# A change to a kernel

A Trainium2 kernel in raw Bass. Each change is traced through the code before it is run; then its result is given, and at the end why.

## The inputs

From the reference program:

~~~python
D_MODEL = 1024
BATCH = 1
SEQ = 256
DEPTH = 1
MIX_WIDTH = D_MODEL
HEAD_DIM = 64
ATTN_WIDTH = MIX_WIDTH // 2
N_ATTN_HEADS = ATTN_WIDTH // HEAD_DIM
CONV_WIDTH = MIX_WIDTH - ATTN_WIDTH
CONV_GROUPS = 8
CONV_KERNEL = 31
MOBA_BLOCK = 256
MOBA_TOPK = 3
Q_CHUNK = 32
N_BUCKETS = 32
MAX_DISTANCE = 1024
FFN_HIDDEN = 2816
FFN_CONV = 3
EPS = 1e-6
NEG = -1e30
kernel_name = "hymba_moba_conformer_convffn_adaln"
_drawn_inputs = setup_inputs
def setup_inputs(seed: int = 0) -> dict:
    key = jax.random.key(seed)
    ks = jax.random.split(key, 20)
    D, F = D_MODEL, FFN_HIDDEN
    n_in = 3 * ATTN_WIDTH + 2 * CONV_WIDTH
    nrm = jax.random.normal
    f32 = jnp.float32
    return {
        "x": nrm(ks[0], (BATCH, SEQ, D), f32),
        "c": nrm(ks[1], (BATCH, D), f32),
        "rel_bias": 0.5 * nrm(ks[2], (N_ATTN_HEADS, N_BUCKETS), f32),
        "ada_w": 0.5 * D ** -0.5 * nrm(ks[3], (DEPTH, D, 6 * D), f32),
        "ada_b": 0.02 * nrm(ks[4], (DEPTH, 6 * D), f32),
        "norm1_g": 1.0 + 0.05 * nrm(ks[5], (DEPTH, D), f32),
        "w_in": D ** -0.5 * nrm(ks[6], (DEPTH, D, n_in), f32),
        "q_norm_g": 1.0 + 0.05 * nrm(ks[7], (DEPTH, HEAD_DIM), f32),
        "k_norm_g": 1.0 + 0.05 * nrm(ks[8], (DEPTH, HEAD_DIM), f32),
        "conv_dw_w": CONV_KERNEL ** -0.5 * nrm(ks[9], (DEPTH, CONV_KERNEL, CONV_WIDTH), f32),
        "conv_dw_b": 0.02 * nrm(ks[10], (DEPTH, CONV_WIDTH), f32),
        "conv_norm_g": 1.0 + 0.05 * nrm(ks[11], (DEPTH, CONV_WIDTH), f32),
        "conv_norm_b": 0.02 * nrm(ks[12], (DEPTH, CONV_WIDTH), f32),
        "w_out": MIX_WIDTH ** -0.5 * nrm(ks[13], (DEPTH, MIX_WIDTH, D), f32),
        "norm2_g": 1.0 + 0.05 * nrm(ks[14], (DEPTH, D), f32),
        "w_up": D ** -0.5 * nrm(ks[15], (DEPTH, D, 2 * F), f32),
        "ffn_dw_w": FFN_CONV ** -0.5 * nrm(ks[16], (DEPTH, FFN_CONV, 2 * F), f32),
        "ffn_dw_b": 0.02 * nrm(ks[17], (DEPTH, 2 * F), f32),
        "w_down": F ** -0.5 * nrm(ks[18], (DEPTH, F, D), f32),
    }
def setup_inputs(seed=0):
    import zlib
    import numpy as np
    out = dict(_drawn_inputs(seed))
    spreads = {}
    factors = {'rel_bias': 2.933,
     'ada_b': 2.775,
     'norm1_g': 6.585,
     'q_norm_g': 8.0,
     'k_norm_g': 8.0,
     'conv_dw_b': 8.0,
     'conv_norm_g': 7.189,
     'conv_norm_b': 29.733,
     'norm2_g': 3.757,
     'ffn_dw_b': 8.0}
    for name, (base, spread) in spreads.items():
        noise = np.random.default_rng([zlib.crc32(name.encode()), seed]).standard_normal(out[name].shape)
        drawn = base * np.exp(spread * noise) if base else spread * noise
        out[name] = __import__('jax').numpy.asarray(drawn.astype(out[name].dtype))
    for name, factor in factors.items():
        out[name] = (out[name] * factor).astype(out[name].dtype)
    return out
~~~

## The kernel

This version passes the check below. Parts that the changes do not touch are left out, as marked.

~~~python
import math
from contextlib import ExitStack
import numpy as np
import concourse.bass as bass
from concourse import mybir
D_MODEL, SEQ = 1024, 256
HEADS, HEAD_DIM = 8, 64
CONV_TAPS, FFN_TAPS = 31, 3
FFN_HIDDEN = 2816
N_BUCKETS, MAX_DISTANCE = 32, 1024
EPS, NEG = 1e-6, -1e30
P = 128
KT = D_MODEL // P
ST = SEQ // P
CT = D_MODEL // 2 // P
# ... lines 16 to 24 left out
ADA_AT_HEAD = (2, 2, 1)
# ... lines 26 to 30 left out
for _s in [("conv", j) for j in range(FIRST, CT)] + [("qk", j) for j in range(CT)] + [("v", 0), ("v", 1)]:
# ... lines 32 to 39 left out
SPLIT = [x for x in STREAM if x[0] != "ada"]
POOL_LOW = range(3, 10)
AT = {x: n for n, x in enumerate(STREAM)}
SP_AT = {x: m for m, x in enumerate(SPLIT)}
# ... lines 44 to 48 left out
for _name, _n in [("c", KT), ("norm1_g", KT), ("norm2_g", KT), ("sh1_b", KT), ("sc1_b", KT), ("sh2_b", KT),
                  ("sc2_b", KT), ("conv_w", CT * CONV_TAPS), ("conv_b", CT), ("gn_g", CT), ("gn_b", CT),
# ... lines 51 to 54 left out
TAPS = [(t, i) for p in (0, 2) for i in range(CONV_TAPS) for t in (p, p + 1)]
PAIR_TAPS = (len(TAPS) // 2, len(TAPS))
# ... lines 57 to 65 left out
def hymba_layer(nc, stream, x_t, x_rows, cols_in, ada_b_gates, rel_bias, out):
# ... lines 67 to 70 left out
    with ctx:
        def sb(name, shape, dt=f32):
            return ctx.enter_context(nc.sbuf_tensor(name, shape, dt))
        def sem(name):
            return ctx.enter_context(nc.semaphore(name))
        bank = [ctx.enter_context(nc.psum_tensor(f"bank{i}", [P, 512], f32)) for i in range(8)]
# ... lines 77 to 81 left out
        act_hi = sb("act_hi", [P, KT, SEQ], f32r)
        act_lo = sb("act_lo", [P, KT, SEQ], f32r)
        xr = sb("xr", [P, ST, D_MODEL])
        gate = sb("gate", [P, 2, D_MODEL])
# ... lines 86 to 93 left out
        ident = sb("ident", [P, P])
# ... lines 95 to 103 left out
        glu = sb("glu", [P, CT, SEQ + CONV_TAPS - 1])
        conv = sb("conv", [P, CT, SEQ])
# ... lines 106 to 108 left out
        qk = sb("qk", [P, CT, 2 * SEQ])
        qk_sq = gate[:, 0, :].rearrange("p (a b) -> p a b", a=2)
# ... lines 111 to 114 left out
        v = gate[:, 1, :].rearrange("p (t n) -> p t n", t=ST)
        prob = sb("prob", [P, 3, 384])
        prob_t = sb("prob_t", [P, 2, 384])
# ... lines 118 to 126 left out
        tmp = qk
# ... lines 128 to 133 left out
        eps = sb("eps", [P, 1])
        spare = sb("spare", [P, 2])
        raw_ready = [sem(f"raw_ready{i}") for i in range(RAW)]
        cols_ready, xt_left, xt_right, xr_ready = (sem(s) for s in ("cols_ready", "xt_left", "xt_right", "xr_ready"))
        gates_b_ready, table_ready = sem("gates_b_ready"), sem("table_ready")
        rows_filled, rows_stored, bias_ready = sem("rows_filled"), sem("rows_stored"), sem("bias_ready")
        norm1_copied, norm1_turned, norm1_read, norm1_scale = (
            sem(s) for s in ("norm1_copied", "norm1_turned", "norm1_read", "norm1_scale"))
        pool_step, ones_ready, consts_ready = sem("pool_step"), sem("ones_ready"), sem("consts_ready")
        ada_used, w_used = sem("ada_used"), sem("w_used")
        lo_rest = sem("lo_rest")
        hi_piece, lo_piece = sem("hi_piece"), sem("lo_piece")
# ... lines 146 to 152 stand in the diff
        sig_ready, glu_ready = sem("sig_ready"), sem("glu_ready")
        tap = sem("tap")
        qk_raw, qk_sq_ready, qk_ssq, qk_std, qk_inverted, qk_turned, qk_rs, qk_bc, qk_normed = (
            sem(s) for s in ("qk_raw", "qk_sq_ready", "qk_ssq", "qk_std", "qk_inverted", "qk_turned", "qk_rs", "qk_bc", "qk_normed"))
        v_ready, rinv_ready, xhat_ready, mixed = sem("v_ready"), sem("rinv_ready"), sem("xhat_ready"), sem("mixed")
        scores, biased, peaked, exped, inverted, normed, turned, turned_copied, attended, att_hi, att_lo = (
            sem(s) for s in ("scores", "biased", "peaked", "exped", "inverted", "normed", "turned", "turned_copied",
                             "attended", "att_hi", "att_lo"))
        gn_mean, gn_centred, gn_sq, gn_ssq, gn_std, gn_inverted, gn_turned, gn_rs, gn_bc, gn_scaled, gn_silu, mix_hi, mix_lo = (
            sem(s) for s in ("gn_mean", "gn_centred", "gn_sq", "gn_ssq", "gn_std", "gn_inverted", "gn_turned", "gn_rs", "gn_bc", "gn_scaled",
                             "gn_silu", "mix_hi", "mix_lo"))
        x2_part, x2_left, x2_right, x2_sq, x2_sq_last, x2_half, x2_std, x2_rs, x2_diag, x2_turned, xn2_full, xn2_hi, xn2_lo, xn2_lo_pool = (
            sem(s) for s in ("x2_part", "x2_left", "x2_right", "x2_sq", "x2_sq_last", "x2_half", "x2_std", "x2_rs", "x2_diag", "x2_turned",
                             "xn2_full", "xn2_hi", "xn2_lo", "xn2_lo_pool"))
        tap2, tap1, tap0, gated, hidden, hid_hi_ready, hid_lo_ready, down_done = (
            sem(s) for s in ("tap2", "tap1", "tap0", "gated", "hidden", "hid_hi_ready", "hid_lo_ready", "down_done"))
        out_part, out_ready, out_left, stored = sem("out_part"), sem("out_ready"), sem("out_left"), sem("stored")
        def col(name, i=0):
            a, _ = COLS[name]
            return cols[:, a + i:a + i + 1]
        def cols_of(name):
            a, n = COLS[name]
            return cols[:, a:a + n]
        def slot(kind, i):
            return raw[:, AT[kind, i] % RAW, :]
        def arrived(eng, kind, i):
            n = AT[kind, i]
            eng.wait_ge(raw_ready[n % RAW], 16 * (n // RAW + 1))
        def parts(m):
            return w_hi[:, m % PARTS, :], w_lo[:, m % PARTS, :]
        def conv_sum(j):
# ... lines 184 to 191 stand in the diff
        @block.sync
        def _(sp):
            sp.dma_start(xt[:, 0:KT // 2, :], x_t[:, 0:KT // 2, :]).then_inc(xt_left, 16)
            sp.dma_start(xt[:, KT // 2:, :], x_t[:, KT // 2:, :]).then_inc(xt_right, 16)
            sp.dma_start(cols[:, :], cols_in).then_inc(cols_ready, 16)
            for n, (kind, i) in enumerate(STREAM):
                if n >= RAW:
                    k0, i0 = STREAM[n - RAW]
                    if k0 == "ada":
                        sp.wait_ge(ada_used, i0 + 1)
                    else:
                        sp.wait_ge(lo_done, SP_AT[k0, i0] + 1)
                        if SP_AT[k0, i0] in POOL_LOW:
                            sp.wait_ge(lo_rest, POOL_LOW.index(SP_AT[k0, i0]) + 1)
# ... lines 206 to 221 left out
        def _(pool):
# ... lines 223 to 234 left out
            chained(nc.gpsimd.memset(ident[:, :], 0.0))
# ... lines 236 to 239 left out
            for half in range(2):
                rows = slice(64 * half, 64 * half + 64)
                chained(nc.gpsimd.memset(flat[rows, half:128:18], 1.0))
                chained(nc.gpsimd.memset(half_mean[rows, rows], 1.0 / 64))
            chained(nc.gpsimd.affine_select(out=ident[:, :], in_=ident[:, :], compare_op=ALU.not_equal, fill=1.0,
# ... lines 245 to 257 left out
            for k in range(POOL_LOWS):
# ... lines 259 to 262 left out
                nc.gpsimd.tensor_tensor(act_lo[:, k, :], xmod[:, k, :], act_hi[:, k, :].bitcast(f32),
# ... lines 264 to 267 left out
            for m in POOL_LOW:
                pool.wait_ge(hi_done, m + 1)
                arrived(pool, *SPLIT[m])
                pool.wait_ge(w_used, m - PARTS + 1)
                nc.gpsimd.tensor_tensor(w_lo[:, m % PARTS, POOL_FROM:], slot(*SPLIT[m])[:, POOL_FROM:],
                                        w_hi[:, m % PARTS, POOL_FROM:].bitcast(f32), ALU.subtract).then_inc(lo_rest, 1)
            for g in range(2):
                pool.wait_ge(gn_centred, g + 1)
                nc.gpsimd.tensor_tensor(xmod[:, 2 * g:2 * g + 2, :], conv[:, 2 * g:2 * g + 2, :],
                                        conv[:, 2 * g:2 * g + 2, :], ALU.mult).then_inc(gn_sq, 1)
            pool.wait_ge(xr_ready, 16)
            for t in range(ST):
                pool.wait_ge(x2_part, 2 * t + 1)
                nc.gpsimd.tensor_tensor(xr[:, t, 0:512], xr[:, t, 0:512], tmp[:, 2 * t, :], ALU.add).then_inc(x2_left, 1)
            for k in range(1, KT, 2):
                pool.wait_ge(xn2_hi, k + 1)
                nc.gpsimd.tensor_tensor(act_lo[:, k, :], xt[:, k, :], act_hi[:, k, :].bitcast(f32),
                                        ALU.subtract).then_inc(xn2_lo_pool, 1)
            pool.wait_ge(out_part, 2 * ST)
            nc.gpsimd.tensor_tensor(out_rows[:, 2 * ST - 1, 0:256], xr[:, ST - 1, 512:768], tmp[:, 1, 0:256],
                                    ALU.add).then_inc(out_left, 1)
        @block.scalar
        def _(act):
            def split_hi(m):
# ... lines 292 to 294 left out
                if m >= PARTS:
                    act.wait_ge(w_used, m - PARTS + 1)
                nc.scalar.activation(w_hi[:, m % PARTS, :], slot(*SPLIT[m]), ACT.Copy).then_inc(hi_done, 1)
# ... lines 298 to 304 left out
            def copy_rows(k):
                act.wait_ge(ada_used, k + 1)
                if k >= 2:
                    act.wait_ge(norm1_turned, k - 1)
                nc.scalar.activation(mod_rows[:, (k % 2) * 2 * P:(k % 2 + 1) * 2 * P], bank[2 + k % 2][:, 0:2 * P],
                                     ACT.Copy).then_inc(norm1_copied, 1)
# ... lines 311 to 313 left out
            def xn_high(k):
                act.wait_ge(xhat_ready, k + 1)
                act.wait_ge(norm1_scale, k + 1)
                nc.scalar.activation(act_hi[:, k, :], xt[:, k, :], ACT.Identity, scale=scale[:, 0, k:k + 1],
                                     bias=shift[:, 0, k:k + 1]).then_inc(xn_hi, 1)
            def split_hi_first(m):
                arrived(act, *SPLIT[m])
                nc.scalar.activation(w_hi[:, m, 0:PIECE], slot(*SPLIT[m])[:, 0:PIECE], ACT.Copy).then_inc(hi_piece, 1)
                nc.scalar.activation(w_hi[:, m, PIECE:], slot(*SPLIT[m])[:, PIECE:], ACT.Copy).then_inc(hi_done, 1)
# ... lines 323 to 332 left out
            def conv_gate(j):
                act.wait_ge(w_used, SP_AT["conv", j] + 1)
# ... lines 335 to 337 left out
            def qk_raw_out(j):
                act.wait_ge(w_used, SP_AT["qk", j] + 1)
                nc.scalar.activation(qk[:, j, :], bank[j % 2][:, :], ACT.Copy).then_inc(qk_raw, 1)
# ... lines 341 to 343 left out
            def after(m):
# ... lines 345 to 347 left out
                elif kind == "qk":
                    qk_raw_out(i)
                    if i == CT - 1:
                        act.wait_ge(qk_ssq, CT)
                        nc.scalar.activation(qk_stat[:, :], bank[6][:, 0:ST * 16], ACT.Sqrt, scale=1.0 / HEAD_DIM,
                                             bias=eps[:, :]).then_inc(qk_std, 1)
            for m in range(SP_AT["v", 1] + 1):
                if m >= 1:
                    after(m - 1)
                if 1 <= m <= SP_AT["v", 1] - 2:
                    split_hi(m + 2)
            def exps(h):
                for t, (a, b, _) in enumerate(ROWS):
                    n = 2 * h + t
                    act.wait_ge(peaked, h + 1)
                    nc.scalar.activation(prob[:, h % 3, a:b], prob[:, h % 3, a:b], ACT.Exp, bias=npeak[:, n:n + 1],
                                         accum_out=total[:, n:n + 1]).then_inc(exped, 1)
            def turn_copy(h):
                act.wait_ge(turned, h + 1)
                if h >= 2:
                    act.wait_ge(attended, h - 1)
# ... lines 369 to 375 stand in the diff
                                     bias=eps[:, :]).then_inc(gn_std, 1)
            def gn_swish():
                for j in range(CT):
                    act.wait_ge(gn_scaled, j + 1)
                    nc.scalar.activation(xmod[:, CT + j, :], conv[:, j, :], ACT.Silu, bias=col("gn_b", j)).then_inc(gn_silu, 1)
            nc.scalar.activation(half2[:, 0:1], eps[:, :], ACT.Exp)
            act.wait_ge(w_used, SP_AT["v", 1] + 1)
            for t in range(ST):
                nc.scalar.activation(v[:, t, :], bank[4 + t][:, :], ACT.Copy).then_inc(v_ready, 1)
            exps(0)
            for h in range(HEADS):
# ... lines 387 to 397 left out
            att_hi_part(CT - 1)
            nc.scalar.activation(half2[:, 0:1], eps[:, :], ACT.Sqrt)
            split_hi(SP_AT["up", 1])
# ... lines 401 to 421 left out
            for n in range(2):
                act.wait_ge(gate_bc, n + 3)
                nc.scalar.activation(gate[:, 1, n * 512:n * 512 + 512], bank[4 + n][:, :], ACT.Copy).then_inc(gate2_ready, 1)
# ... lines 425 to 428 left out
            split_hi(SP_AT["up", 2])
            def tap_two(t):
                act.wait_ge(w_used, SP_AT["up", t] + 1)
# ... lines 432 to 440 left out
            def hid_high(t):
                act.wait_ge(hidden, t + 1)
                if t >= 4:
                    act.wait_ge(w_used, SP_AT["down", t // 2 - 2] + 1)
                nc.scalar.activation(hid_hi[:, t % 4, :], hid[:, t % 2, :], ACT.Copy).then_inc(hid_hi_ready, 1)
            m0 = SP_AT["up", 0]
# ... lines 447 to 458 left out
        def _(dve):
            def split_lo(m):
# ... lines 461 to 464 left out
                if m >= PARTS:
                    dve.wait_ge(w_used, m - PARTS + 1)
# ... lines 467 to 470 left out
            nc.vector.tensor_tensor(xmod[:, KT // 2:, :], xt[:, KT // 2:, :], xt[:, KT // 2:, :], ALU.mult).then_inc(xsq_right, 1)
# ... lines 472 to 476 left out
            nc.vector.tensor_scalar(q_gain[:, :], col("q_g"), HEAD_DIM ** -0.5, None, ALU.mult)
# ... lines 478 to 485 left out
            def xn_low(k):
                dve.wait_ge(xn_full, k + 1)
                dve.wait_ge(xn_hi, k + 1)
                nc.vector.tensor_tensor(act_lo[:, k, :], xmod[:, k, :], act_hi[:, k, :].bitcast(f32),
                                        ALU.subtract).then_inc(xn_lo, 1)
            def norm1_columns(k):
                dve.wait_ge(norm1_turned, k + 1)
                columns = bank[6 + k % 2]
                nc.vector.tensor_tensor(shift[:, 0, k:k + 1], columns[:, 2 * k:2 * k + 1], col("sh1_b", k), ALU.add)
                nc.vector.tensor_tensor(scale[:, 0, k:k + 1], columns[:, 2 * k + 1:2 * k + 2], col("sc1_b", k),
                                        ALU.add).then_inc(norm1_read, 1)
                dve.wait_ge(norm1_read, k + 1)
                nc.vector.scalar_tensor_tensor(scale[:, 0, k:k + 1], scale[:, 0, k:k + 1], 1.0, col("norm1_g", k), ALU.add,
# ... lines 499 to 505 stand in the diff
                turned_rows = bank[4][:, :].rearrange("p (j q r) -> p q j r", j=4, q=4)
                nc.vector.tensor_tensor(shift[:, 1, :].rearrange("p (q j) -> p q j", q=2), turned_rows[:, 0:2, :, 0],
                                        cols_of("sh2_b").rearrange("p (q j) -> p q j", q=2), ALU.add)
                nc.vector.tensor_tensor(scale[:, 1, :].rearrange("p (q j) -> p q j", q=2), turned_rows[:, 2:4, :, 0],
                                        cols_of("sc2_b").rearrange("p (q j) -> p q j", q=2), ALU.add).then_inc(mod_cols_read, 1)
                dve.wait_ge(mod_cols_read, 1)
                nc.vector.scalar_tensor_tensor(scale[:, 1, :], scale[:, 1, :], 1.0, cols_of("norm2_g"), ALU.add,
                                               ALU.mult).then_inc(mod_cols_read, 1)
                dve.wait_ge(mod_cols_read, 2)
            for k in range(KT):
                nc.vector.tensor_tensor(xt[:, k, :], xt[:, k, :], rinv[:, :], ALU.mult).then_inc(xhat_ready, 1)
                norm1_columns(k)
                dve.wait_ge(xhat_ready, k + 1)
                nc.vector.tensor_scalar(xmod[:, k, :], xt[:, k, :], scale[:, 0, k:k + 1], shift[:, 0, k:k + 1],
                                        ALU.mult, ALU.add).then_inc(xn_full, 1)
# ... lines 521 to 524 left out
                elif k == 2:
                    split_lo_first(1)
                elif k == KT - 1:
                    split_lo(FIRST)
            done_taps, glus = [0], [0]
            def taps(n):
                for n_tap in range(done_taps[0], min(done_taps[0] + n, len(TAPS))):
                    j, i = TAPS[n_tap]
                    if glus[0] <= j:
                        return
                    w = col("conv_w", j * CONV_TAPS + i)
                    if i == 0:
                        dve.wait_ge(glu_ready, j + 1)
                        nc.vector.tensor_scalar(conv_sum(j), glu[:, j, 0:SEQ], w, col("conv_b", j), ALU.mult,
                                                ALU.add).then_inc(tap, 1)
                    else:
                        dve.wait_ge(tap, TAPS.index((j, i - 1)) + 1)
                        to = conv_sum(j) if i < CONV_TAPS - 1 else conv[:, j, :]
                        nc.vector.scalar_tensor_tensor(to, glu[:, j, i:i + SEQ], w, conv_sum(j),
                                                       ALU.mult, ALU.add).then_inc(tap, 1)
                    done_taps[0] = n_tap + 1
            def after(m):
                kind, j = SPLIT[m]
                if kind == "conv":
                    dve.wait_ge(sig_ready, j + 1)
                    nc.vector.tensor_tensor(glu[:, j, CONV_TAPS - 1:], bank[4 + j if j < FIRST else j % 2][:, SEQ:2 * SEQ],
                                            glu_gate[:, j % 2, :], ALU.mult).then_inc(glu_ready, 1)
                    glus[0] += 1
            dve.wait_ge(consts_ready, 1)
            for m in range(SP_AT["v", 0] + 1):
                if m >= 1:
# ... lines 556 to 563 stand in the diff
                both = conv[:, 2 * g:2 * g + 2, :].rearrange("p a b -> p (a b)")
                nc.vector.tensor_tensor(both, both, bank[GN_BANK[g]][:, :], ALU.subtract).then_inc(gn_centred, 1)
            def gn_scale():
                dve.wait_ge(gn_sq, 2)
                for j in range(CT):
                    dve.wait_ge(gn_bc, j // 2 + 1)
                    half = slice((j % 2) * SEQ, (j % 2) * SEQ + SEQ)
                    nc.vector.scalar_tensor_tensor(conv[:, j, :], conv[:, j, :], col("gn_g", j),
                                                   bank[GN_BANK[j // 2]][:, half], ALU.mult, ALU.mult).then_inc(gn_scaled, 1)
            def mix_parts():
                for j in range(CT):
                    dve.wait_ge(gn_silu, j + 1)
                    nc.vector.tensor_copy(act_hi[:, CT + j, :], xmod[:, CT + j, :]).then_inc(mix_hi, 1)
                for j in range(CT):
                    dve.wait_ge(mix_hi, j + 1)
                    nc.vector.tensor_tensor(act_lo[:, CT + j, :], xmod[:, CT + j, :], act_hi[:, CT + j, :].bitcast(f32),
                                            ALU.subtract).then_inc(mix_lo, 1)
            def qk_normalise(j):
                dve.wait_ge(qk_bc, j + 1)
                dve.wait_ge(qk_raw, j + 1)
                for part, gain in enumerate((q_gain[:, :], col("k_g"))):
                    cut = slice(part * SEQ, (part + 1) * SEQ)
                    nc.vector.scalar_tensor_tensor(qk[:, j, cut], qk[:, j, cut], gain, bank[j % 2][:, cut], ALU.mult,
                                                   ALU.mult).then_inc(qk_normed, 1)
            dve.wait_ge(qk_std, 1)
            nc.vector.reciprocal(qk_inv[:, :], qk_stat[:, :]).then_inc(qk_inverted, 1)
# ... lines 590 to 603 stand in the diff
                    dve.wait_ge(turned, h - 2)
                for t, (a, b, c) in enumerate(ROWS):
                    n = 2 * h + t
                    nc.vector.tensor_tensor_reduce(prob[:, h % 3, a:b], bank[h % 2][:, a:b], bias[:, h, SEQ - 1 - c::-1],
                                                   1.0, 2 * NEG, ALU.add, ALU.max, peak[:, n:n + 1]).then_inc(biased, 1)
                dve.wait_ge(biased, 2 * h + 2)
                nc.vector.tensor_scalar(npeak[:, 2 * h:2 * h + 2], peak[:, 2 * h:2 * h + 2], -1.0, None,
                                        ALU.mult).then_inc(peaked, 1)
            def normalise(h):
                dve.wait_ge(exped, 2 * h + 2)
                nc.vector.reciprocal(rtotal[:, 2 * h:2 * h + 2], total[:, 2 * h:2 * h + 2]).then_inc(inverted, 1)
                dve.wait_ge(inverted, h + 1)
                for t, (a, b, _) in enumerate(ROWS):
                    n = 2 * h + t
                    last = nc.vector.tensor_scalar(prob[:, h % 3, a:b], prob[:, h % 3, a:b], rtotal[:, n:n + 1], None,
                                                   ALU.mult)
# ... lines 620 to 626 stand in the diff
            add_bias(1)
            for h in range(HEADS):
                normalise(h)
                if h == 4:
# ... lines 631 to 639 stand in the diff
                if h == 2:
                    dve.wait_ge(gn_std, 1)
                    nc.vector.reciprocal(gn_inv[:, :], gn_stat[:, :]).then_inc(gn_inverted, 1)
                    mod_rows_out()
                elif h == 3:
                    dve.wait_ge(gn_turned, 1)
                    nc.vector.tensor_copy(gn_rstd[:, :], bank[6][0:8, SEQ:2 * SEQ]).then_inc(gn_rs, 1)
                    norm2_columns()
                elif h == 5:
                    mix_parts()
                if h % 2 == 0 and h >= 2:
                    att_lo_part(h // 2 - 1)
                if h in LOW_AT_HEAD:
                    split_lo(LOW_AT_HEAD[h])
            att_lo_part(CT - 1)
            dve.wait_ge(xr_ready, 16)
            def x2_diagonal(t):
                dve.wait_ge(x2_std, t + 1)
                nc.vector.reciprocal(rinv2[:, t:t + 1], rms2[:, t:t + 1]).then_inc(x2_rs, 1)
                dve.wait_ge(x2_rs, t + 1)
                nc.vector.tensor_scalar(diag[:, t, :], ident[:, :], rinv2[:, t:t + 1], None, ALU.mult).then_inc(x2_diag, 1)
# ... lines 661 to 667 stand in the diff
                if t == 1:
                    x2_diagonal(0)
                dve.wait_ge(x2_part, 2 * t + 2)
                nc.vector.tensor_tensor(xr[:, t, 512:], xr[:, t, 512:], tmp[:, 2 * t + 1, :], ALU.add).then_inc(x2_right, 1)
            dve.wait_ge(x2_right, ST)
            nc.vector.tensor_tensor_reduce(out_rows[:, 2 * ST - 1, :], xr[:, ST - 1, 512:], xr[:, ST - 1, 512:], 1.0, 0.0,
                                           ALU.mult, ALU.add, ssq2[:, 2 * ST - 1:]).then_inc(x2_sq_last, 1)
            x2_diagonal(1)
            split_lo(SP_AT["up", 1])
            for k in range(KT):
                dve.wait_ge(xn2_full, k + 1)
                nc.vector.tensor_copy(act_hi[:, k, :], xt[:, k, :]).then_inc(xn2_hi, 1)
                if k % 2 == 1:
                    dve.wait_ge(xn2_hi, k)
                    nc.vector.tensor_tensor(act_lo[:, k - 1, :], xt[:, k - 1, :], act_hi[:, k - 1, :].bitcast(f32),
                                            ALU.subtract).then_inc(xn2_lo, 1)
            def earlier_taps(t):
                for g in range(2):
                    dve.wait_ge(tap2, 2 * t + g + 1)
                    nc.vector.scalar_tensor_tensor(ug[:, t % 2, g, 1:], bank[4 + 2 * (t % 2) + g][:, 0:SEQ - 1],
                                                   col("ffn_w", (g * FT + t) * FFN_TAPS + 1), ug[:, t % 2, g, 1:],
                                                   ALU.mult, ALU.add).then_inc(tap1, 1)
                for g in range(2):
                    dve.wait_ge(tap1, 2 * t + g + 1)
                    nc.vector.scalar_tensor_tensor(ug[:, t % 2, g, 2:], bank[4 + 2 * (t % 2) + g][:, 0:SEQ - 2],
                                                   col("ffn_w", (g * FT + t) * FFN_TAPS), ug[:, t % 2, g, 2:],
                                                   ALU.mult, ALU.add).then_inc(tap0, 1)
            def gate_hidden(t):
# ... lines 696 to 698 left out
                nc.vector.tensor_tensor(hid[:, t % 2, :], ug[:, t % 2, 0, :], silu_g[:, t % 2, :],
                                        ALU.mult).then_inc(hidden, 1)
            def hid_low(t):
                dve.wait_ge(hid_hi_ready, t + 1)
                if t >= 4:
                    dve.wait_ge(w_used, SP_AT["down", t // 2 - 2] + 1)
                nc.vector.tensor_tensor(hid_lo[:, t % 4, :], hid[:, t % 2, :], hid_hi[:, t % 4, :].bitcast(f32),
                                        ALU.subtract).then_inc(hid_lo_ready, 1)
            m0 = SP_AT["up", 0]
# ... lines 708 to 716 left out
            for i in range(2 * ST - 1):
                half = slice((i % 2) * 512, (i % 2) * 512 + 512)
# ... lines 719 to 721 left out
                nc.vector.tensor_tensor(tmp[:, i % 2, :], bank[i][:, :], gate[:, 1, half], ALU.mult).then_inc(out_part, 1)
                dve.wait_ge(out_part, i + 1)
                nc.vector.tensor_tensor(out_rows[:, i, :], xr[:, i // 2, half], tmp[:, i % 2, :], ALU.add).then_inc(out_ready, 1)
            dve.wait_ge(down_done, 2 * ST)
            dve.wait_ge(out_ready, 2)
            for a in (0, 256):
                nc.vector.tensor_tensor(tmp[:, 1, a:a + 256], bank[2 * ST - 1][:, a:a + 256], gate[:, 1, 512 + a:768 + a],
                                        ALU.mult).then_inc(out_part, 1)
            dve.wait_ge(out_part, 2 * ST + 1)
            nc.vector.tensor_tensor(out_rows[:, 2 * ST - 1, 256:], xr[:, ST - 1, 768:], tmp[:, 1, 256:],
                                    ALU.add).then_inc(out_ready, 1)
        @block.tensor
        def _(pe):
            def product(o, stat, mov, first, last):
                (sh, sl), (mh, ml) = stat, mov
                nc.tensor.matmul(o, sh, mh, start=first, stop=False)
                nc.tensor.matmul(o, sh, ml, start=False, stop=False)
                return nc.tensor.matmul(o, sl, mh, start=False, stop=last)
# ... lines 740 to 742 left out
            def acts(k, a, n):
                return act_hi[:, k, a:a + n], act_lo[:, k, a:a + n]
            def ready(m):
                pe.wait_ge(lo_done, m + 1)
                pe.wait_ge(hi_done, m + 1)
                if m in POOL_LOW:
                    pe.wait_ge(lo_rest, POOL_LOW.index(m) + 1)
            def ada(n, to):
                arrived(pe, "ada", n)
                k = n % KT
                if n == 2 * KT:
                    pe.wait_ge(tap, PAIR_TAPS[0])
                for q in range(4):
# ... lines 756 to 764 stand in the diff
                last.then_inc(mod_cols_ready, 1)
            def keep_clock(n, to):
                for _ in range(n):
                    nc.tensor.transpose(bank[to][:, 0:P], ident[:, :], ident[:, :])
            pe.wait_ge(ones_ready, 1)
            for _ in range(8):
                nc.tensor.matmul(bank[3][:, 0:P], ones[:, :], ones[:, :], start=True, stop=True)
            for k in range(KT):
                pe.wait_ge(xsq_left if k < KT // 2 else xsq_right, 1)
                last = nc.tensor.matmul(bank[7][:, 0:SEQ], ones[:, :], xmod[:, k, :], start=(k == 0), stop=(k == KT - 1))
            last.then_inc(ssq_ready, 1)
            def ada_rows(k):
# ... lines 777 to 785 left out
                last.then_inc(ada_used, 1)
# ... lines 787 to 797 left out
            def first_products(k, tiles=range(FIRST)):
# ... lines 799 to 803 left out
                for m in tiles:
# ... lines 805 to 807 left out
                    elif k == 2:
                        ready(m)
                    for c in range(2):
                        last = product(bank[m + 4 * c][:, c * SEQ:(c + 1) * SEQ], weights(m, k * 2 * P + c * P, P),
                                       acts(k, 0, SEQ), k == 0, k == KT - 1)
                    if k == KT - 1:
                        last.then_inc(w_used, 1)
# ... lines 815 to 818 left out
            keep_clock(16, 5)
# ... lines 820 to 839 left out
            def pair(m, to):
                for c in range(2):
                    for k in range(KT):
                        last = product(bank[to][:, c * SEQ:(c + 1) * SEQ], weights(m, k * 2 * P + c * P, P),
                                       acts(k, 0, SEQ), k == 0, k == KT - 1)
                last.then_inc(w_used, 1)
            ada_at = [KT]
            def later_ada(after):
                for _ in range(ADA_AFTER.get(after, 0)):
                    ada(ada_at[0], 2)
                    ada_at[0] += 1
            for j in range(FIRST, CT):
                m = SP_AT["conv", j]
# ... lines 853 to 865 left out
            def qk_turn():
                pe.wait_ge(qk_inverted, 1)
                for t in range(ST):
                    last = nc.tensor.transpose(bank[6][0:16, SEQ + t * P:SEQ + (t + 1) * P],
                                               qk_inv[:, t * 16:(t + 1) * 16], ident[:, :])
                last.then_inc(qk_turned, 1)
            for j in range(CT):
                m = SP_AT["qk", j]
                ready(m)
                if j < 2:
                    pe.wait_ge(glu_ready, CT - 1 + j)
# ... lines 877 to 882 left out
            def qk_spread(j):
# ... lines 884 to 886 left out
                else:
                    pe.wait_ge(qk_sq_ready, CT)
# ... lines 889 to 892 left out
            def gn_means(g):
                pe.wait_ge(tap, PAIR_TAPS[g])
                for c in range(2):
                    last = nc.tensor.matmul(bank[GN_BANK[g]][:, c * SEQ:(c + 1) * SEQ], half_mean[:, :],
                                            conv[:, 2 * g + c, :], start=True, stop=True)
                last.then_inc(gn_mean, 1)
            def gn_squares():
                for c in range(CT):
                    pe.wait_ge(gn_sq, c // 2 + 1)
                    for t in range(ST):
                        a = t * 8 + 2 * c
                        last = nc.tensor.matmul(bank[6][:, a:a + 2], xmod[:, c, t * P:(t + 1) * P],
                                                to_group[:, 0, 0:2], start=True, stop=True)
                last.then_inc(gn_ssq, 1)
            def gn_turn():
                pe.wait_ge(gn_inverted, 1)
                for t in range(ST):
                    last = nc.tensor.transpose(bank[6][0:8, SEQ + t * P:SEQ + (t + 1) * P], gn_inv[:, t * 8:(t + 1) * 8],
                                               ident[:, :])
                last.then_inc(gn_turned, 1)
            def gn_spread():
                pe.wait_ge(gn_rs, 1)
                for c in range(CT):
                    last = nc.tensor.matmul(bank[GN_BANK[c // 2]][:, (c % 2) * SEQ:(c % 2) * SEQ + SEQ],
                                            from_group[0:8, c, :], gn_rstd[:, :], start=True, stop=True)
                    if c % 2 == 1:
                        last.then_inc(gn_bc, 1)
            def v_half(i, t):
                m = SP_AT["v", i]
                ready(m)
                for k in range(KT // 2):
                    kk = i * KT // 2 + k
                    last = product(bank[4 + t][:, :], acts(kk, t * P, P), weights(m, k * 512, 512),
                                   kk == 0, kk == KT - 1)
                return last
            def late_ada(n):
# ... lines 929 to 947 stand in the diff
            def head_scores(h):
                j, r = h // 2, slice(64 * (h % 2), 64 * (h % 2) + 64)
                pe.wait_ge(qk_normed, max(2 * (j + 1), 2 * CT if h < 2 else 0))
                if h >= 2:
                    pe.wait_ge(biased, 2 * (h - 1))
                for t, (a, b, _) in enumerate(ROWS):
                    last = nc.tensor.matmul(bank[h % 2][:, a:b], qk[r, j, t * P:(t + 1) * P], qk[r, j, SEQ:SEQ + b - a],
                                            start=True, stop=True)
                last.then_inc(scores, 1)
            def head_turn(h):
                pe.wait_ge(normed, h + 1)
                if h >= 1:
                    pe.wait_ge(turned_copied, h)
                for t in range(3):
                    last = nc.tensor.transpose(bank[2][:, t * P:(t + 1) * P], prob[:, h % 3, t * P:(t + 1) * P],
                                               ident[:, :])
                last.then_inc(turned, 1)
            def head_values(h):
                pe.wait_ge(turned_copied, h + 1)
# ... lines 967 to 975 stand in the diff
                                 gates_b[32 * n:32 * n + 1, :], start=True, stop=True,
                                 tile_position=(32 * n, 0)).then_inc(gate_bc, 1)
            def out_part(i, banks=range(2 * ST)):
                m, k = SP_AT["out", i // 2], OUT_TILES[i]
                ready(m)
                if k >= CT:
                    pe.wait_ge(mix_lo, k - CT + 1)
                else:
# ... lines 984 to 1005 stand in the diff
                elif h == 3:
# ... lines 1007 to 1013 stand in the diff
                    out_part(0, [0, 3])
                    pe.wait_ge(gn_scaled, CT)
                    out_part(0, [1, 2])
                elif h == 5:
                    out_part(1).then_inc(w_used, 1)
                    out_part(2)
                elif h == 6:
                    out_part(3).then_inc(w_used, 1)
                    out_part(4)
                else:
# ... lines 1024 to 1031 stand in the diff
            for t in range(ST):
# ... lines 1033 to 1044 stand in the diff
                pe.wait_ge(x2_right, t + 1)
                for k in range(KT):
                    last = nc.tensor.matmul(bank[k // 2][:, (k % 2) * SEQ + t * P:(k % 2) * SEQ + (t + 1) * P],
                                            xr[:, t, k * P:(k + 1) * P], diag[:, t, :], start=True, stop=True)
                    if t == ST - 1:
                        last.then_inc(x2_turned, 1)
            def up_pair():
                for t in range(2):
                    ready(SP_AT["up", t])
                pe.wait_ge(gate2_ready, 2)
                pe.wait_ge(x2_part, 2 * ST)
                def step(t, k):
                    for g in range(2):
                        last = product(bank[4 + 2 * t + g][:, 0:SEQ], weights(SP_AT["up", t], k * 2 * P + g * P, P),
                                       acts(k, 0, SEQ), k == 0, k == KT - 1)
# ... lines 1060 to 1067 left out
                last.then_inc(w_used, 1)
                for k in range(SHARED_K, KT):
                    last = step(1, k)
                last.then_inc(w_used, 1)
            def up(t):
                m = SP_AT["up", t]
                ready(m)
                pe.wait_ge(tap0, 2 * (t - 1))
                for g in range(2):
                    for k in range(KT):
                        last = product(bank[4 + 2 * (t % 2) + g][:, 0:SEQ], weights(m, k * 2 * P + g * P, P),
                                       acts(k, 0, SEQ), k == 0, k == KT - 1)
                last.then_inc(w_used, 1)
            def down(i):
                m = SP_AT["down", i]
# ... lines 1083 to 1087 left out
                for f, b in order:
# ... lines 1089 to 1091 left out
                    last = product(bank[b][:, :], h, weights(m, f * D_MODEL + n * 512, 512),
# ... lines 1093 to 1095 left out
                if i < FT // 2 - 1:
                    last.then_inc(w_used, 1)
# ... lines 1098 to 1100 left out
def _layout(x, c, rel_bias, ada_w, ada_b, norm1_g, w_in, q_norm_g, k_norm_g, conv_dw_w, conv_dw_b, conv_norm_g,
# ... lines 1102 to 1118 left out
    for j, s in enumerate(pairs(w_in, 16, 12, CT)):
        slots["conv", j] = s
    for j, s in enumerate(pairs(w_in, 0, 4, CT)):
# ... lines 1122 to 1135 left out
    parts = {
        "c": by_tile(a["c"][0]), "norm1_g": by_tile(a["norm1_g"][0]), "norm2_g": by_tile(a["norm2_g"][0]),
        "sh1_b": by_tile(b[0]), "sc1_b": by_tile(b[1]), "sh2_b": by_tile(b[3]), "sc2_b": by_tile(b[4]),
        "conv_w": a["conv_dw_w"][0].reshape(CONV_TAPS, CT, P).transpose(2, 1, 0).reshape(P, -1),
# ... lines 1140 to 1167 left out
~~~

## The check

Each version is built for the chip and then run in the instruction-level simulator with its race detector on. The run must end, and the outputs must be finite and agree with the reference within bounds. A version can fail by a data race, a semaphore race, a deadlock, NaN or inf, wrong values, a read of memory that it has not written, or a refusal by the build. The simulator fills memory that was never written with NaN and refuses most reads of bytes that still belong to an earlier tile. The race detector takes semaphore waits and drains, with what follows from them, as order. Queue order serves between TensorE's matmuls and transposes, except in the row-tile case below; on another engine it does not order a compute instruction's write after an earlier compute instruction's read, whatever the distance. It also counts as data races, when nothing orders them, two engines on one PSUM bank and 32-partition quadrant, reads included; two matmuls from different row tiles of one tiling mode into one bank and quadrant; and two Pool instructions in which different Q7 cores both read or both write the same 16 partitions, the cores being counted from each operand's start partition. A wait on an engine's compute instruction covers its earlier compute instructions. Most reads of SBUF or PSUM bytes last written under another tensor's name are refused, padding included.

## Change 1, to the kernel above

~~~diff
--- before.py
+++ after.py
@@ -146,7 +146,7 @@
         hi_done, lo_done = sem("hi_done"), sem("lo_done")
         silu_c_ready, xsq_left, xsq_right, ssq_ready, rms_ready = (
             sem(s) for s in ("silu_c_ready", "xsq_left", "xsq_right", "ssq_ready", "rms_ready"))
-        mod_done, mod_rows_ready, mod_cols_ready = sem("mod_done"), sem("mod_rows_ready"), sem("mod_cols_ready")
+        mod_rows_ready, mod_cols_ready = sem("mod_rows_ready"), sem("mod_cols_ready")
         mod_cols_read = sem("mod_cols_read")
         gate_bc, gate_ready, gate2_ready = sem("gate_bc"), sem("gate_ready"), sem("gate2_ready")
         xn_full, xn_hi, xn_lo, xn_lo_pool = (sem(s) for s in ("xn_full", "xn_hi", "xn_lo", "xn_lo_pool"))
@@ -184,8 +184,8 @@
             return bank[CONV_BANK[j // 2]][:, (j % 2) * SEQ:(j % 2) * SEQ + SEQ]
         POOL_LOWS = 5
         ROWS = [(0, P, P), (P, 384, 0)]
-        GN_BANK = (6, 5)
-        OUT_BANK = 4
+        GN_BANK = (6, 3)
+        OUT_BANK = (4, 3, 6, 7)
         HIGH_AT_HEAD = {0: SP_AT["out", 0], 2: SP_AT["out", 1], 4: SP_AT["out", 2], 5: SP_AT["out", 3], 6: SP_AT["up", 0]}
         LOW_AT_HEAD = {1: SP_AT["out", 0], 4: SP_AT["out", 1], 5: SP_AT["out", 2], 6: SP_AT["out", 3], 7: SP_AT["up", 0]}
         block = ctx.enter_context(nc.Block())
@@ -369,7 +369,7 @@
                 nc.scalar.activation(prob_t[:, h % 2, :], bank[2][:, 0:384], ACT.Copy).then_inc(turned_copied, 1)
             def att_hi_part(j):
                 act.wait_ge(attended, 2 * j + 2)
-                nc.scalar.activation(act_hi[:, j, :], bank[3][:, 0:SEQ], ACT.Copy).then_inc(att_hi, 1)
+                nc.scalar.activation(act_hi[:, j, :], bank[5][:, 0:SEQ], ACT.Copy).then_inc(att_hi, 1)
             def gn_deviation():
                 act.wait_ge(gn_ssq, 1)
                 nc.scalar.activation(gn_stat[:, :], bank[6][:, 0:ST * 8], ACT.Sqrt, scale=1.0 / 64,
@@ -499,7 +499,7 @@
                                                ALU.mult).then_inc(norm1_scale, 1)
                 dve.wait_ge(norm1_scale, k + 1)
             def mod_rows_out():
-                dve.wait_ge(mod_done, 2)
+                dve.wait_ge(ada_used, 3 * KT)
                 nc.vector.tensor_copy(mod_rows[:, :], bank[7][:, :]).then_inc(mod_rows_ready, 1)
             def norm2_columns():
                 dve.wait_ge(mod_cols_ready, 1)
@@ -556,8 +556,10 @@
                     after(m - 1)
                 if 1 <= m <= SP_AT["v", 1] - 2:
                     split_lo(m + 2)
-                if 2 <= m:
+                if 2 <= m < SP_AT["v", 0]:
                     taps(14)
+                elif m == SP_AT["v", 0]:
+                    taps(13)
             def gn_centre(g):
                 dve.wait_ge(gn_mean, g + 1)
                 dve.wait_ge(tap, PAIR_TAPS[g])
@@ -590,14 +592,16 @@
             taps(4)
             dve.wait_ge(qk_turned, 1)
             nc.vector.tensor_copy(qk_rstd[:, :], bank[6][0:16, SEQ:2 * SEQ]).then_inc(qk_rs, 1)
-            taps(len(TAPS))
+            taps(7)
             qk_normalise(0)
             qk_normalise(1)
-            dve.wait_ge(mod_done, 1)
+            dve.wait_ge(ada_used, 2 * KT)
             dve.wait_ge(gates_b_ready, 16)
             nc.vector.tensor_tensor(gates_b[:, :], bank[2][:, :], gates_b[:, :], ALU.add).then_inc(mod_rows_ready, 1)
+            taps(9)
             qk_normalise(2)
             qk_normalise(3)
+            taps(4)
             def add_bias(h):
                 dve.wait_ge(scores, h + 1)
                 if h >= 3:
@@ -620,7 +624,7 @@
                 last.then_inc(normed, 1)
             def att_lo_part(j):
                 dve.wait_ge(att_hi, j + 1)
-                nc.vector.tensor_tensor(act_lo[:, j, :], bank[3][:, 0:SEQ], act_hi[:, j, :].bitcast(f32),
+                nc.vector.tensor_tensor(act_lo[:, j, :], bank[5][:, 0:SEQ], act_hi[:, j, :].bitcast(f32),
                                         ALU.subtract).then_inc(att_lo, 1)
             dve.wait_ge(bias_ready, 16)
             add_bias(0)
@@ -631,9 +635,12 @@
                     gn_scale()
                 if h == 0:
                     gn_centre(0)
-                    gn_centre(1)
                 elif h + 1 < HEADS:
                     add_bias(h + 1)
+                if h == 0:
+                    taps(len(TAPS))
+                elif h == 1:
+                    gn_centre(1)
                 if h in (1, 2):
                     dve.wait_ge(gate_bc, h)
                     nc.vector.tensor_copy(gate[:, 0, h * 512 - 512:h * 512], bank[4][:, :]).then_inc(gate_ready, 1)
@@ -661,7 +668,7 @@
             def gated_mixer(i):
                 half = slice((i % 2) * 512, (i % 2) * 512 + 512)
                 dve.wait_ge(mixed, i + 1)
-                nc.vector.tensor_tensor(tmp[:, i, :], bank[OUT_BANK + i][:, :], gate[:, 0, half], ALU.mult).then_inc(x2_part, 1)
+                nc.vector.tensor_tensor(tmp[:, i, :], bank[OUT_BANK[i]][:, :], gate[:, 0, half], ALU.mult).then_inc(x2_part, 1)
             for t in range(ST):
                 gated_mixer(2 * t)
                 gated_mixer(2 * t + 1)
@@ -756,9 +763,6 @@
                     last = nc.tensor.matmul(bank[to][32 * q:32 * q + 32, :], silu_c[:, k:k + 1].to_broadcast([P, 32]),
                                             slot("ada", n)[:, 512 * q:512 * q + 512], start=(k == 0), stop=(k == KT - 1))
                 last.then_inc(ada_used, 1)
-            def ada_end(groups):
-                pe.wait_ge(ada_used, groups * KT)
-                nc.tensor.transpose(bank[7 if groups == 2 else 5][:, SEQ:SEQ + P], ident[:, :], ident[:, :]).then_inc(mod_done, 1)
             def turn_mod_rows(to):
                 for j in range(4):
                     last = nc.tensor.transpose(bank[to][:, j * P:(j + 1) * P], mod_rows[:, j * P:(j + 1) * P], ident[:, :])
@@ -929,19 +933,15 @@
                 for _ in range(n):
                     ada(ada_at[0], 2 if ada_at[0] < 2 * KT else 7)
                     ada_at[0] += 1
-                    if ada_at[0] == 2 * KT:
-                        ada_end(2)
             v_half(0, 0)
             qk_squares(CT - 1)
             v_half(0, 1).then_inc(w_used, 1)
             qk_turn()
-            if ada_at[0] == 2 * KT:
-                ada_end(2)
-            late_ada(3)
+            late_ada(2)
             qk_spread(0)
             qk_spread(1)
             v_half(1, 0)
-            late_ada(1)
+            late_ada(2)
             qk_spread(2)
             qk_spread(3)
             v_half(1, 1).then_inc(w_used, 1)
@@ -967,9 +967,9 @@
                 r = slice(64 * (h % 2), 64 * (h % 2) + 64)
                 if h % 2 == 0 and h >= 2:
                     pe.wait_ge(att_lo, h // 2)
-                nc.tensor.matmul(bank[3][r, 0:SEQ], v[:, 0, h * 64:(h + 1) * 64], prob_t[:, h % 2, 0:SEQ],
+                nc.tensor.matmul(bank[5][r, 0:SEQ], v[:, 0, h * 64:(h + 1) * 64], prob_t[:, h % 2, 0:SEQ],
                                  start=True, stop=False)
-                nc.tensor.matmul(bank[3][r, P:SEQ], v[:, 1, h * 64:(h + 1) * 64], prob_t[:, h % 2, SEQ:384],
+                nc.tensor.matmul(bank[5][r, P:SEQ], v[:, 1, h * 64:(h + 1) * 64], prob_t[:, h % 2, SEQ:384],
                                  start=False, stop=True).then_inc(attended, 1)
             def spread_gate(n):
                 nc.tensor.matmul(bank[4 if n < 2 else 2 + n][:, :], ones[32 * n:32 * n + 1, :],
@@ -984,22 +984,19 @@
                     pe.wait_ge(att_lo, k + 1)
                 for b in banks:
                     t, n = b // 2, b % 2
-                    last = product(bank[OUT_BANK + b][:, :], acts(k, t * P, P),
+                    last = product(bank[OUT_BANK[b]][:, :], acts(k, t * P, P),
                                    weights(m, (i % 2) * D_MODEL + n * 512, 512), i == 0, i == KT - 1)
                 return last
             head_scores(0)
             head_scores(1)
             gn_means(0)
             pe.wait_ge(v_ready, ST)
-            gn_means(1)
             for h in range(HEADS):
                 if 1 < h + 1 < HEADS:
                     head_scores(h + 1)
                 head_turn(h)
                 if h == 0:
                     spread_gate(0)
-                elif h == 1:
-                    gn_squares()
                 elif h == 2:
                     pe.wait_ge(gate_ready, 1)
                     spread_gate(1)
@@ -1007,7 +1004,7 @@
                     pe.wait_ge(mod_rows_ready, 2)
                     pe.wait_ge(gate_ready, 2)
                     turn_mod_rows(4)
-                    keep_clock(7, 5)
+                    keep_clock(7, 2)
                     gn_spread()
                 elif h == 4:
                     pe.wait_ge(mod_cols_read, 2)
@@ -1024,8 +1021,10 @@
                     out_part(5).then_inc(w_used, 1)
                 if h < len(ADA_AT_HEAD):
                     late_ada(ADA_AT_HEAD[h])
-                    if h == len(ADA_AT_HEAD) - 1:
-                        ada_end(3)
+                if h == 0:
+                    gn_means(1)
+                elif h == 1:
+                    gn_squares()
                 head_values(h)
                 if h == 2:
                     gn_turn()
@@ -1033,12 +1032,12 @@
                 out_part(6, [2 * t, 2 * t + 1])
                 for b in (2 * t, 2 * t + 1):
                     out_part(7, [b]).then_inc(mixed, 1)
-            nc.tensor.transpose(bank[3][:, 0:P], ident[:, :], ident[:, :]).then_inc(w_used, 1)
+            nc.tensor.transpose(bank[2][:, 0:P], ident[:, :], ident[:, :]).then_inc(w_used, 1)
+            pe.wait_ge(att_lo, CT)
             for n in range(2):
                 pe.wait_ge(x2_part, n + 1)
                 spread_gate(2 + n)
             pe.wait_ge(biased, 2 * HEADS)
-            pe.wait_ge(att_lo, CT)
             for t in range(ST):
                 pe.wait_ge(x2_diag, t + 1)
                 pe.wait_ge(x2_left, t + 1)
~~~

### Trace

1. The diff, in order.
- `mod_done` goes; `mod_rows_out` waits `ada_used >= 3*KT` and the `gates_b` add waits `ada_used >= 2*KT`; `ada_end` and its calls go.
- `GN_BANK` (6,5) becomes (6,3). `OUT_BANK` 4..7 becomes (4,3,6,7).
- The attention output moves from bank 3 to bank 5 (`att_hi_part`, `att_lo_part`, `head_values`).
- The taps are re-spread: 13 at m = v0, then 4, 7, 9, 4, and the rest at head 0.
- `gn_centre(1)` moves to DVE head 1. `gn_means(1)` moves to PE head 0, `gn_squares` to after `late_ada` at head 1.
- `late_ada` 3+1 becomes 2+2.
- `keep_clock(7, 5)` becomes `keep_clock(7, 2)` at head 3.
- The tail transpose moves from bank 3 to bank 2, and the `att_lo` wait moves ahead of `spread_gate(2)` and `spread_gate(3)`.

2. `ada_used` counts. The old `ada_end(3)` needed 24 increments, and 4 + 5 late calls plus the first 8 leave 7 for `later_ada`, so `ada_at` is 15 entering the v section. `late_ada(2)` runs n=15 (bank 2) and n=16 (bank 7), the next `late_ada(2)` runs 17 and 18, and the heads run 19..23. The increment sits on the q=3 matmul, the last of each n. The check lets a wait cover earlier PE instructions, and the Trainium skill (TensorE page) says MATMULs complete in program order. All increments are PE's, so 16 and 24 are unambiguous. Bank 2 is complete at 16 and bank 7 at 24. Closed.

3. Does a late ada make a cycle with arrivals? n=15 and above were already after `qk_turn`, which needs `qk_inverted`, which DVE issues after its `split_lo(9)`. The arrival of v1 therefore never depended on ada 15 or later. n=16 waits `tap >= 62`. Taps by hand, with the convs at 0..3, qk at 4..7 and v0 at 8 (FIRST is 2, from `split_lo_first(1)`, `split_lo(FIRST)` and `split_lo(m + 2)` starting at 3): m=2 gives 14, m=3 28, m=4 42, m=5 56, m=6 70. 62 is reached at m=6, before any wait on PE's late section. Closed.

4. Remaining taps: m=7 84, m=8 97, +4 = 101, +7 = 108, +9 = 117, +4 = 121. Three remain: (3,29), (2,30), (3,30). `taps(len(TAPS))` at head 0 clips to 124. Each waits on `TAPS.index((j, i - 1)) + 1`, so the accumulation stays ordered. Nothing is skipped.

5. Which bank holds the second pair's sums is set in `CONV_BANK`, left out. At this stage 0/1 serve qk, 2 ada, 4/5 v, 6 statistics and 7 the first pair (n=16 waits on it), which leaves 3. With bank 3, does anything write it while taps still run at head 0? PE head 0 writes bank 2 (`head_turn`), 4 (`spread_gate(0)`), 7 (ada) and then bank 3 in `gn_means(1)`, behind `pe.wait_ge(tap, PAIR_TAPS[1])` = 124. `head_values(0)` writes bank 5, whose v contents ACT has read by `pe.wait_ge(v_ready, ST)`. Closed by those two waits.

6. Can the postponed `gn_centre(1)` deadlock? PE head 0: `head_turn(0)`, ada, `gn_means(1)` needing tap 124. DVE head 0: `normalise(0)`, `gn_centre(0)` (the mean was issued before the loop), taps. Nothing there waits on later PE work. DVE head 1: `normalise(1)` needs `exped` 4, `add_bias(2)` needs `scores` 3, issued by PE at the start of head 1, and then `gn_centre(1)`. PE head 1 reaches `gn_squares` after `head_turn(1)`, which already needs `normed` 2. DVE's path from there to `gn_centre(1)` asks ACT for nothing more. The ACT loop is partly left out, but its `gn_deviation` already had to follow `exps(1)` because the old `gn_squares` also came after `head_turn(1)`. No cycle.

7. Bank 3 as GN bank: `gn_spread` writes it after `gn_squares` waited `gn_sq` 2, which follows `gn_centred` 2, the last read. `gn_scale` reads it, then `out_part(0, [1, 2])` writes banks 3 and 6 after `pe.wait_ge(gn_scaled, CT)`. Bank 7 for `out_part(0, [0, 3])` follows `mod_cols_read` 2, which is after the `mod_rows` copy. Closed.

8. Bank 5 as attention output: head h even waits `att_lo >= h//2`, so heads 2, 4 and 6 rewrite it only after DVE has read it; ACT's read precedes DVE's through `att_hi`. `spread_gate(3)` writes bank 5 after the moved `pe.wait_ge(att_lo, CT)`. `spread_gate(2)` writes bank 4 after `x2_part` 1. Closed.

9. `keep_clock(7, 2)` at head 3. Its body is `nc.tensor.transpose(bank[to][:, 0:P], ident...)`, so it writes bank 2, columns 0..127, all 128 partitions, seven times. PE's order at head 3: `head_scores(4)`; `head_turn(3)`, which transposes `prob` into `bank[2][:, t * P:(t + 1) * P]` for t=0..2 and raises `turned` to 4; `pe.wait_ge(mod_rows_ready, 2)`; `pe.wait_ge(gate_ready, 2)`; `turn_mod_rows(4)`; `keep_clock(7, 2)`; `gn_spread`; `head_values(3)`.
The reader is ACT's `turn_copy(3)`: `act.wait_ge(turned, 4)`, then a copy of `bank[2][:, 0:384]` into `prob_t`, raising `turned_copied` to 4.

10. Does some wait put that copy before `keep_clock`? `head_turn(3)` waits `turned_copied >= 3`, which covers head 2 only. `mod_rows_ready` 2 comes from DVE's `mod_rows_out` at head 2, and `gate_ready` 2 from DVE's gate copy at head 2; neither waits on `turned_copied` 4. `turn_mod_rows` and `keep_clock` contain no wait. `gn_rs` is waited inside `gn_spread`, after `keep_clock`. The first wait for `turned_copied >= 4` is in `head_values(3)`, later still. So PE's writes to bank 2 and ACT's read of the same columns are unordered. The old target, bank 5, had no such pending reader. The Trainium skill (PSUM page) adds that a TensorE write with a ScalarE read in one bank and quadrant is a collision. If PE wins, columns 0..127 hold the identity in place of head 3's transposed probabilities. The suspicion stands.

11. The tail transpose into bank 2 is different: `head_values(7)` has waited `turned_copied >= 8`, so the last reader has finished. Later `xr` transposes write banks 0..3 after `x2_right`, `x2_left` and `x2_diag`, and bank 3's mixer read belongs to `x2_part` 2, which `x2_right` 1 follows on DVE through its wait on `x2_part >= 2`. Closed.

12. Weighing: semaphore counts, arrivals and the bank swaps hold, and no cycle appears. One fault remains, met at head 3: clock-keeping transposes into bank 2 with no order against `turn_copy(3)`. The lack of order holds on every schedule, and the race detector should report it before the outputs are compared. Wrong values would be only its possible consequence. The forecast is a data race on PSUM bank 2.

Verdict before the run: it fails with a data race (chance of passing: 4 in 100).

### Result

The version deadlocked.

~~~text
DeadlockException: Deadlock detected!
simulate(): machine quiescent with 12 timeline(s) still parked — deadlock:
  Core 0: DVE waits for PE, PE waits for DVE.
  Core 0: DVE is stuck at I-1332 (EventSemaphore, just before kernel.py:611): scores (Sem160) is 3 and must be >= 4. PE I-2775 (Matmult, kernel.py:954) would add 1, but comes 33 instructions after I-2734, where PE is stuck; 4 more instructions would add to it.
  Core 0: PE is stuck at I-2734 (EventSemaphore, just before kernel.py:744): lo_done (Sem128) is 11 and must be >= 13. DVE I-1389 (TensorTensor, kernel.py:468) would add 1, but comes 40 instructions after I-1332, where DVE is stuck; 35 more instructions would add to it.
  Core 0: SP is stuck at I-134 (DMACopy, kernel.py:206): ada_used (Sem122) is 21 and must be >= 22. PE I-2751 (Matmult, kernel.py:763) would add 1, but comes 16 instructions after I-2734, where PE is stuck; 2 more instructions would add to it.
  Core 0: ACT is stuck at I-482 (Activation, kernel.py:375): gn_ssq (Sem174) is 0 and must be >= 1. PE I-2768 (Matmult, kernel.py:908) would add 1, but comes 28 instructions after I-2734, where PE is stuck.
  Core 0: PL is stuck at I-332 (EventSemaphor
~~~

## Trying a fix

The printed message, cut in its PL line, parks PE in `ready` at `lo_done` 11, needing 13, so `m` is 12, likely `("out", 2)`. DVE at `scores` 3 is in `add_bias(3)`, head 2. PE has not issued `head_scores(3)`, so it is in head 1. Removing `elif h == 1:` with `gn_squares()` sends head 1 into the final `else:`, which runs `out_part(5)`, whose `i // 2` is 2. Its weights are split only at DVE head 5, behind `scores` 4. The SP and ACT waits follow from PE. Head 1 must bypass that branch; naming head 7 also stops the extra `w_used` increment. Step 10's separate race remains: `keep_clock(7, 2)` needs a bank without a pending reader. `GN_BANK[1]` is free then, as `gn_squares` waited for `gn_sq` 2.

~~~diff
--- before.py
+++ after.py
@@ -1005,5 +1005,5 @@
                     pe.wait_ge(gate_ready, 2)
                     turn_mod_rows(4)
-                    keep_clock(7, 2)
+                    keep_clock(7, GN_BANK[1])
                     gn_spread()
                 elif h == 4:
@@ -1018,5 +1018,5 @@
                     out_part(3).then_inc(w_used, 1)
                     out_part(4)
-                else:
+                elif h == 7:
                     out_part(5).then_inc(w_used, 1)
                 if h < len(ADA_AT_HEAD):
~~~

Head 1 now goes from `spread_gate`-free `head_turn(1)` to `late_ada(2)` and `gn_squares`, then head 2 issues `scores` 4. The clock transposes write bank 3 after its last mean was read and before `gn_spread` overwrites it, so bank 2 stays intact for `turn_copy(3)`. The main risk is a later fault at heads 2 to 7 or in the tail that the deadlock hid, through the left-out ACT order. The printed bank waits close, so a pass is likely. Chance of passing: 88 in 100.

The patched version passed the check.

The pass confirms that head 1 had to stay out of the last branch; the patched version was not run on a chip. That `m` = 12 is `("out", 2)` rests on the order of `STREAM`, whose lines are left out; the message's `lo_done` of 11, with only out 0 split by DVE head 2, fits it. `elif h == 7:` cures the deadlock and gives up no part of the change but the target of `keep_clock`. By the code, moving that target to bank 3 removes the race of step 10, but no run tested that hunk alone. No other printed place needs mending.

## Why change 1 failed

A wait whose increment lies behind the waiter in a cycle never ends; this follows from the code. Before the change, head 1 had a branch of its own, so the final `else:` served only head 7, after DVE had split those weights. A chip would hang too, since these are the kernel's own semaphore waits; the Trainium skill's page on debugging hangs names unsatisfiable waits as a cause.

The trace in hindsight. Step 6 went wrong. It says "PE head 1 reaches `gn_squares` after `head_turn(1)`" and ends "No cycle", assuming that a removed `elif` leaves head 1 with nothing in its place. Step 1 likewise recorded the edit only as a moved call. The printed `else:` over `out_part(5)`, read for h = 1, with `LOW_AT_HEAD` giving out 2 at head 5, would have shown the stall. Step 12's "no cycle appears" and "One fault remains" fall with it, as does its ranking: head 3 is never reached. Its "semaphore counts, arrivals and the bank swaps hold" is too wide as well: the `else` at head 1 would also have written the four `OUT_BANK` banks early.

The race of steps 9 and 10 stands by the code, though no run shows it, since the deadlock came first. The patched version lacks it: `keep_clock(7, GN_BANK[1])` writes bank 3, whose last reader, `gn_centre(1)`, is ordered by the `gn_sq` 2 wait in `gn_squares`. The counts of steps 2 to 4 hold.

To carry over. When a change removes an `elif` from a chain that ends in `else`, run the chain for the removed value: it may now take the `else`, with that branch's waits and increments. Compare each such wait with the point where the other engine raises it.
